# A change to a kernel

A Trainium2 kernel in raw Bass. Each change is traced through the code before it is run; then its result is given, and at the end why.

## The inputs

From the reference program:

~~~python
D_MODEL = 1024
BATCH = 1
SEQ = 512
DEPTH = 2
GRID_W = 64
CTX_LEN = 256
EPS = 1e-6
F_MIN = 1e-6
A_HEAD_DIM = 128
A_HEADS = D_MODEL // (2 * A_HEAD_DIM)
A_WIDTH = A_HEADS * A_HEAD_DIM
HGRN_CHUNK = 64
B_GROUPS = 4
B_WIDTH = D_MODEL - A_WIDTH
B_GROUP_DIM = B_WIDTH // B_GROUPS
B_CHUNK = 128
EV_IN = 5 * A_WIDTH + 2 * B_WIDTH
C_WIDTH = D_MODEL // 4
C_GROUPS = 4
C_GROUP_DIM = C_WIDTH // C_GROUPS
MLA_V_DIM = 128
MLA_HEADS = (D_MODEL - C_WIDTH) // MLA_V_DIM
MLA_NOPE = 128
MLA_ROPE = 64
MLA_QK = MLA_NOPE + MLA_ROPE
Q_LORA = 384
KV_LORA = 256
OD_IN = C_WIDTH + Q_LORA + KV_LORA + MLA_ROPE
ROPE_THETA = 10000.0
ATTN_BLOCK = 128
D_FF = 2816
CONV_W = 3
DEPTH_2 = 1
DN_HEADS = 8
DN_DK = 128
DN_DV = 128
DN_QK_WIDTH = DN_HEADS * DN_DK
DN_WIDTH = DN_HEADS * DN_DV
CONV_K = 4
CHUNK = 64
DIL_CONFIGS = ((128, 1), (512, 4), (2048, 16))
HEADS_PER_GROUP = 4
ATTN_HEADS = HEADS_PER_GROUP * len(DIL_CONFIGS)
ATTN_HEAD_DIM = 64
N_IN = sum(IN_SPLITS)
def setup_inputs(seed=0):
    out = dict(first_inputs(seed))
    for name, value in second_inputs(seed + 1).items():
        if name != "x":
            out[name + "_2"] = value
    return out
def setup_inputs(seed=0):
    import zlib
    import numpy as np
    out = dict(_drawn_inputs(seed))
    spreads = {}
    factors = {'ctx': 6.292,
     'norm_mix_w': 7.522,
     'norm_ffn_w': 6.319,
     'ev_onorm_w': 8.0,
     'ev_vnorm_w': 8.0,
     'ev_bs': 3.466,
     'od_qa_norm_w': 8.0,
     'od_w_qb': 2.769,
     'od_kva_norm_w': 8.0,
     'od_q_norm_w': 8.0,
     'od_k_norm_w': 8.0,
     'ffn_conv_b': 8.0,
     'norm_w_2': 7.359,
     'ada_b_2': 8.0,
     'a_log_2': 2.986,
     'dn_norm_w_2': 8.0,
     'final_norm_w_2': 2.781}
    for name, (base, spread) in spreads.items():
        noise = np.random.default_rng([zlib.crc32(name.encode()), seed]).standard_normal(out[name].shape)
        drawn = base * np.exp(spread * noise) if base else spread * noise
        out[name] = jnp.asarray(drawn.astype(out[name].dtype))
    for name, factor in factors.items():
        out[name] = (out[name] * factor).astype(out[name].dtype)
    return out
~~~

## The kernel

This version passes the check below. Parts that the changes do not touch are left out, as marked.

~~~python
import concourse.bass as bass
from concourse import mybir
from contextlib import ExitStack
F32 = mybir.dt.float32
F32R = mybir.dt.float32r
ALU = mybir.AluOpType
ACT = mybir.ActivationFunctionType
AX = mybir.AxisListType
P = 128
D = 1024
DT = D // P
CTX = 256
LAT = 512
TOK = CTX + LAT
# ... lines 15 to 21 left out
class Core:
    def __init__(self, nc, ctx):
        self.nc = nc
        self.ctx = ctx
        self.spent, self.current = [], []
        self.raw = self.keep("w_raw", [P, 2, RING_W])
        self.whi = self.keep("w_hi", [P, 2, RING_W], F32R)
        self.wlo = self.keep("w_lo", [P, 2, RING_W], F32R)
        self.w_loaded = [ctx.enter_context(nc.semaphore(f"w_loaded{j}")) for j in range(2)]
        self.hi_done = ctx.enter_context(nc.semaphore("w_hi_done"))
        self.lo_done = ctx.enter_context(nc.semaphore("w_lo_done"))
        self.tiles = 0
        self.split_ahead = 0
        self.rstd = self.keep("rstd", [P, TOK])
    def keep(self, name, shape, dt=F32):
        return self.ctx.enter_context(self.nc.sbuf_tensor(name, shape, dt))
# ... lines 38 to 42 left out
    def signals(self, stage, names):
        new = [self.nc.alloc_semaphore(f"{stage}_{n}") for n in names.split()]
        self.current = self.current + new
        return new
# ... lines 47 to 64 left out
class Side:
    def __init__(self, K, c, name, w_t, w_first, first, n, rows, scratch, bias, mod, buffers=None):
        nc = self.nc = K.nc
        self.w_t, self.w_first, self.first, self.n = w_t, w_first, first, n
        self.rows, self.scratch, self.bias, self.mod = rows, scratch, bias, mod
        self.vecs = rows.shape[1]
        self.raw, self.sum = buffers if buffers is not None else (
            c.enter_context(nc.sbuf_tensor(f"{name}_side_raw", [P, 2, D], F32)),
            c.enter_context(nc.sbuf_tensor(f"{name}_side_sum", [P, 2, self.vecs], F32)))
        loaded0, loaded1, self.summed, self.biased = K.signals(
            name, "side_loaded0 side_loaded1 side_summed side_biased")
        self.loaded = [loaded0, loaded1]
    @staticmethod
    def plan(start, n, tiles, phase=0):
# ... lines 79 to 101 left out
class Scaled:
    PAIR = 2
    def __init__(self, K, name, hi, lo, x, segs, scales, waits):
        self.K, self.hi, self.lo, self.x, self.segs, self.scales, self.waits = K, hi, lo, x, segs, scales, waits
        self.first = []
        at = 0
        for a, b, scale, shift in segs:
            at += self.PAIR
            self.first.append(at)
            at += b - a
        self.one_more, self.ready, self.shift_hi, self.hi_done, self.lo_done = K.signals(
            name, "one_more scale_ready shift_hi hi_done lo_done")
# ... lines 114 to 117 left out
        pair, last = self.PAIR, self.first[-1]
# ... lines 119 to 160 left out
class Flow:
    def __init__(self, K, c, name, w, n, kt, rhs_hi, rhs_lo, t0, T, on_act, on_dve, nxt, extra="", side=None,
# ... lines 163 to 165 left out
        self.K, self.name, self.w, self.n, self.kt, self.T, self.t0 = K, name, w, n, kt, T, t0
        self.nxt, self.side, self.rms_of, self.after, self.parts = nxt, side, rms_of, after, parts
        self.hi, self.lo = ([t[:, k, :] for k in range(kt)] if not isinstance(t, list) else t
                            for t in (rhs_hi, rhs_lo))
# ... lines 170 to 180 left out
        self.mm_done, self.free, self.more = names[0], names[1:a + 1], names[a + 1:]
        if rms_of is not None:
            self.square = square if square is not None else c.enter_context(
                nc.sbuf_tensor(f"{name}_square", [P, 3, T], F32))
            self.rms_ps = (rms_ps if rms_ps is not None else c.enter_context(
                nc.psum_tensor(f"{name}_rms_ps", [P, 1024], F32)))[:, 1024 - T:1024]
# ... lines 187 to 196 left out
        K.split_ahead = self.then
# ... lines 198 to 235 left out
        K, n = self.K, self.n
# ... lines 237 to 245 left out
        K, nc = self.K, self.K.nc
# ... lines 247 to 281 left out
        K, nc = self.K, self.K.nc
# ... lines 283 to 318 left out
        K, nc = self.K, self.K.nc
# ... lines 320 to 375 left out
def product(K, name, w, n, kt, rhs_hi, rhs_lo, t0, T, on_act, on_dve, nxt, extra="", side=None, rms_of=None,
            busy=0):
# ... lines 378 to 400 left out
def copy_out(K, dst, func, others=()):
# ... lines 402 to 414 left out
def model_norm(K, name, x, t0, T, mods, hi=None, lo=None, plain=None, work=None,
               rows=None, given=True):
# ... lines 417 to 419 left out
    with ExitStack() as c:
        if work is None:
            work = c.enter_context(nc.sbuf_tensor(f"{name}_work", [P, DT, T], F32))
# ... lines 423 to 427 left out
        with K.block() as block:
# ... lines 429 to 450 left out
            def _(sp):
                if rows is not None:
                    sp.dma_start(rows[0], rows[1]).then_inc(rows_in, 16)
# ... lines 454 to 493 left out
        last = g.K.nc.scalar.activation(dst[:, a:b], dst[:, a:b], ACT.Identity, bias=g.K.shift[:, i % 2, v:v + 1])
    last.then_inc(signal, 1)
def times_roots(g, dve, dst, i):
    K, nc = g.K, g.K.nc
# ... lines 498 to 510 left out
class FeedForward:
    def __init__(self, K, c, name, x, t0, T, scaled, w_up, w_down, conv_w, conv_b, gates, nxt, acc, first,
                 hid_hi, hid_lo, pairs, side, plans, makes, square, rms_ps):
        self.K, self.T, self.conv_w, self.conv_b = K, T, conv_w, conv_b
# ... lines 515 to 597 left out
class Arena:
    def __init__(self, nc, name):
        self.nc, self.name, self.base = nc, name, nc.sbuf_base
    def at(self, n, offset, shape, dt=F32):
        return self.nc.alloc_sbuf_tensor_at(f"{self.name}_{n}", shape, dt, offset=self.base + offset)
A_HEADS = 4
# ... lines 604 to 607 left out
class Bounds:
    def __init__(self, K, c, lb_cols):
        self.nc, self.lb_cols = K.nc, lb_cols
        self.lb = c.enter_context(K.nc.sbuf_tensor("gf_lb", [P, 5, 2 * A_HEADS], F32))
        self.up, self.e_done, self.p_inv, self.p_done, self.lb_done, self.ready = K.signals(
            "gf", "logits_up e_done p_inv p_done lb_done one_minus")
# ... lines 614 to 628 left out
class Start:
    GROUPS = DT // 2
    def __init__(self, K, A, x, col, cols, mod, scale, h_hi, h_lo, raw, square, weights, rows, rms_ps, row_ps, turn_ps,
                 row):
        self.nc = K.nc
        self.K, self.A, self.x, self.cols, self.mod, self.scale = K, A, x, cols, mod, scale
        self.c, self.bias, self.norm_w = col("c"), col("ada_b0"), col("norm_mix0")
        self.h_hi, self.h_lo, self.raw, self.square, self.weights, self.rows = h_hi, h_lo, raw, square, weights, rows
        self.rms_ps, self.row_ps, self.turn_ps, self.row = rms_ps, row_ps, turn_ps, row
        G = self.GROUPS
        self.x_in = K.signals("st", " ".join(f"x_in{m}" for m in range(G)))
        self.ada_in = [K.signals("st", " ".join(f"ada_in{g}_{m}" for m in range(4))) for g in range(G)]
        (self.cols_in, self.ident_in, self.rest_in, self.rows_in, self.silu_done, self.ones_set, self.squared, self.added,
         self.total, self.logged, self.rooted, self.summed, self.copied, self.turned, self.modded, self.ready,
         self.scaled, self.hi_done, self.lo_done, self.rows_done) = K.signals(
            "st", "cols_in ident_in rest_in rows_in silu_done ones_set squared added total logged rooted summed copied "
            "turned modded ready scaled hi_done lo_done rows_done")
        self.segs = [(0, CTX, 1), (CTX, TOK, 0)]
        K.split_ahead = 2
    def sp(self, sp):
        K, A = self.K, self.A
# ... lines 650 to 663 left out
        sp.dma_start(self.rows[0], self.rows[1]).then_inc(self.rows_in, 16)
        sp.dma_start(K.ones64[:, :], A["ones64"]).then_inc(self.rest_in, 16)
        sp.wait_ge(self.rest_in, 16)
    def act(self, act):
        K, nc, x = self.K, self.nc, self.x
# ... lines 669 to 709 left out
        nc.scalar.activation(self.rows[0], self.rows[0], ACT.Silu).then_inc(self.rows_done, 1)
    def dve(self, dve):
        K, nc, x, mod = self.K, self.nc, self.x, self.mod
# ... lines 713 to 761 left out
    def pe(self, pe):
        K, nc = self.K, self.nc
        c = self.c.rearrange("p (k v) -> p k v", v=2)
        def rows(g, pieces):
# ... lines 766 to 806 left out
def even_projections(K, w, h_hi, h_lo, q, v, z, lb_cols, side, nxt, make_start):
# ... lines 808 to 810 left out
    with ExitStack() as c:
        bounds = Bounds(K, c, lb_cols)
        acc = [c.enter_context(nc.psum_tensor(f"qvz_acc{j}", [P, 1024], F32)) for j in range(2)]
# ... lines 814 to 888 left out
class Recurrence:
    def __init__(self, K, c, q, v, z, masks, masks_in, work, taken):
        nc = self.nc = K.nc
        self.K, self.q, self.v, self.z, self.masks_in = K, q, v, z, masks_in
# ... lines 893 to 903 left out
        self.k, self.S, self.state = ([taken(f"{n}{d}", 1, work)[:, 0, :] for d in range(2)]
                                      for n in ("k", "S", "state"))
        self.kt = taken("kt", 1, work)[:, 0, :]
        self.eb_end = [c.enter_context(nc.sbuf_tensor(f"gl_eb_end{d}", [P, H], F32)) for d in range(2)]
        bank = [c.enter_context(nc.psum_tensor(f"gl_bank{m}", [P, 512], F32)) for m in range(4)]
        self.ps_s, self.ps_u, self.ps_o = bank[0:2], bank[2], bank[3]
# ... lines 910 to 1089 left out
    def pe(self, pe):
# ... lines 1091 to 1130 left out
        def scores(n, half):
# ... lines 1132 to 1134 left out
            if n:
                pe.wait_ge(self.merged, 5 * (n - 1) + 2 * half + 2)
# ... lines 1137 to 1149 left out
class ChunkMix:
    HALF = TOK // 2
    TURNS = 12
    def __init__(self, K, c, ws_in, bs_in, weights, out, work, taken):
        nc = self.nc = K.nc
        self.K, self.out, self.weights, self.ws_in, self.bs_in = K, out, weights, ws_in, bs_in
        W = B_GROUPS * CHUNK
        self.ws = taken("ws", 1, work)[:, 0, :]
        self.bs = taken("bs", 1, work)[0:1, 0, :]
        gb = taken("gb", 3, work).rearrange("p a b -> p (a b)")
        self.gb = [gb[:, j * TOK:(j + 1) * TOK] for j in range(2)]
        rest = taken("sq", 3, work).rearrange("p a b -> p (a b)")
        self.sq = self.vt = rest[:, 0:TOK]
        self.roots = rest[:, TOK:2 * TOK]
        self.ps = c.enter_context(nc.psum_tensor("cm_ps", [P, 512], F32))
        (self.loaded, self.squared, self.summed, self.logged, self.rooted, self.normed, self.turned, self.vt_in,
         self.mixed, self.mix_out, self.gated) = K.signals(
            "cm", "loaded squared summed logged rooted normed turned vt_in mixed mix_out gated")
    def half(self, t, a):
# ... lines 1169 to 1180 left out
        at, _, width = f.banks[part]
# ... lines 1182 to 1195 left out
    def act(self, act, f):
        nc, K, H = self.nc, self.K, self.HALF
        for g in range(B_GROUPS):
# ... lines 1199 to 1215 left out
            for a in range(2):
                yield
                act.wait_ge(self.turned, 2 * g + a + 1)
                nc.scalar.activation(self.half(self.vt, a), self.ps[:, 0:H], ACT.Copy).then_inc(self.vt_in, 1)
# ... lines 1220 to 1225 left out
        nc, K, H = self.nc, self.K, self.HALF
# ... lines 1227 to 1277 left out
def recurrence_and_mix(K, A, h_hi, h_lo, q, v, z, y_mlp, weights, x, nxt):
    nc = K.nc
    with ExitStack() as c:
        W = A_HEADS * CHUNK
        rest = c.enter_context(nc.sbuf_tensor("ev_rest", [P, 17, W], F32))
        rows = x[:, :, :].rearrange("p a t -> p (a t)").rearrange("p (r w) -> p r w", w=W)
        free = {"x": rows, "rest": rest[:, :, :]}
        at = {"x": 0, "rest": 0}
# ... lines 1286 to 1293 left out
        flow = Flow(K, c, "uv", A["ev_uv"], 2 * B_GROUPS, DT, h_hi, h_lo, 0, TOK,
                    [(0, cm.gelus)], [(2, cm.gate)],
                    nxt, acc=[c.enter_context(nc.psum_tensor(f"uv_acc{j}", [P, 512], F32)) for j in range(3)], parts=2)
        flow_times = even(flow.slots, 0, 196)
        mix_times = []
        for g in range(B_GROUPS):
            done = flow_times[(g + 1) * DT - 1]
# ... lines 1301 to 1317 left out
class GatedReadout:
    TURNS = 8
    def __init__(self, K, c, o, g, weights, y_mlp, hi, lo):
        nc = self.nc = K.nc
        self.K, self.o, self.g, self.weights, self.y_mlp, self.hi, self.lo = K, o, g, weights, y_mlp, hi, lo
        self.sq = c.enter_context(nc.sbuf_tensor("gr_sq", [P, 2, TOK], F32))
        self.roots = c.enter_context(nc.sbuf_tensor("gr_roots", [P, TOK], F32))
        self.ps = [c.enter_context(nc.psum_tensor(f"gr_ps{j}", [P, 1024], F32)) for j in range(2)]
        (self.squared, self.total, self.logged, self.rooted, self.normed, self.gated, self.hi_done,
         self.mlp_hi) = K.signals("gr", "squared total logged rooted normed gated hi_done mlp_hi")
# ... lines 1328 to 1387 left out
def layer0(K, nc, A, x, x_back, col, cols, mods, mod0, scale1, y_hi, y_lo):
    E = Arena(nc, "st")
# ... lines 1390 to 1392 left out
    with ExitStack() as even_:
# ... lines 1394 to 1397 left out
        with ExitStack() as hctx:
            h_hi, h_lo = ev("h_hi", [P, DT, TOK], F32R, hctx), ev("h_lo", [P, DT, TOK], F32R, hctx)
            with ExitStack() as ac:
                v, z = ev("v", [P, H, TOK], F32, ac), ev("z", [P, 2 * H, TOK], F32, ac)
                with ExitStack() as rc:
                    rows = ev("rows", [P, 3, D], F32, rc)
# ... lines 1404 to 1441 left out
def middle(K, nc, A, x, col, mods, mods1, mod1, scale1, scale2, E, y_hi, y_lo, od):
# ... lines 1443 to 1448 left out
    rows, scratch = E.at("rows", E.ROWS, [P, 2, D]), E.at("scratch", E.ROWS + 8 * D, [P, D])
    raw, sums = E.at("side_raw", E.ROWS + 12 * D, [P, 2, D]), E.at("side_sum", E.ROWS + 20 * D, [P, 2, 2])
    K.shift = E.at("shift", E.ROWS + 20 * D + 32, [P, 2, 2])
    sq = E.at("sq", E.HID, [P, 2, 3, TOK])
    both = [(0, CTX, 1), (CTX, TOK, 0)]
    with ExitStack() as c:
        acc = [c.enter_context(nc.psum_tensor(f"mid_acc{j}", [P, 1024], F32)) for j in range(2)]
        rms_ps = c.enter_context(nc.psum_tensor("mid_rms_ps", [P, 1024], F32))
# ... lines 1457 to 1472 left out
        kv, fq, q_hi, q_lo = (od[n] for n in ("kv", "fq", "q_hi", "q_lo"))
# ... lines 1474 to 1489 left out
        at, times = 0.0, []
# ... lines 1491 to 1496 left out
        with K.block() as block:
            @block.sync
            def _(sp):
                sp.dma_start(rows[:, :, :], A["c_rows"]).then_inc(rows_in, 16)
# ... lines 1501 to 1506 left out
            def _(act):
                act.wait_ge(rows_in, 16)
                nc.scalar.activation(rows[:, :, :], rows[:, :, :], ACT.Silu).then_inc(rows_done, 1)
# ... lines 1510 to 1519 left out
class Columns:
    def __init__(self, widths):
        self.at, self.width = {}, 0
        for name, width in widths:
            self.at[name] = (self.width, width)
            self.width += width
# ... lines 1526 to 1544 left out
def program(nc, A, out, taps):
    with ExitStack() as ctx:
        K = Core(nc, ctx)
        K.ident = K.keep("ident", [P, P])
        K.ones = K.keep("ones", [P, P])
        K.ones64 = K.keep("ones64", [P, P])
        K.eps = K.keep("eps", [P, 1])
# ... lines 1552 to 1563 left out
        E = Arena(nc, "mid")
# ... lines 1565 to 1568 left out
        y_hi, y_lo = (E.at(f"y_{part}", end - (2 - m) * DT * TOK * 4, [P, DT, TOK], F32R)
                      for m, part in enumerate(("hi", "lo")))
        od, at = {}, end
# ... lines 1572 to 1578 left out
MLA_HEADS = 6
MLA_SCALE = float(128 + 64) ** -0.5
class Norms:
    TURNS = 3
    def __init__(self, K, name):
        self.K, self.nc, self.name = K, K.nc, name
        (self.squared, self.total, self.logged, self.rooted, self.normed, self.hi_done, self.split) = K.signals(
            name, "squared total logged rooted normed hi_done split")
    def begin(self, c, jobs, sq, roots):
        self.jobs, self.sq, self.roots = jobs, sq, roots
# ... lines 1589 to 1596 left out
    def at(self, j):
        T = self.width(j)
        return [(1024 - T, T - LAT), (512, LAT)] if T > LAT else [(512, T)]
    def dve(self, dve):
        nc, n = self.nc, len(self.jobs)
        for j in range(n + 2):
            if 2 <= j and self.jobs[j - 2][5]:
                dve.wait_ge(self.hi_done, self.parts_by[j - 2])
                hi, lo = self.jobs[j - 2][5]
                for m, tile in enumerate(self.jobs[j - 2][0]):
                    nc.vector.tensor_tensor(lo[m], tile, hi[m].bitcast(F32), ALU.subtract).then_inc(self.split, 1)
            if j < n:
                tiles, weights, ones, scale, waits, parts, _ = self.jobs[j]
# ... lines 1610 to 1617 left out
            if 1 <= j <= n:
                dve.wait_ge(self.rooted, j)
                for tile, weight in zip(self.jobs[j - 1][0], self.jobs[j - 1][1]):
# ... lines 1621 to 1626 left out
    def pe(self, pe):
        nc, n = self.nc, len(self.jobs)
        for j in range(n + 2):
            yield
            if j < n:
                tiles, weights, ones, scale, waits, parts, _ = self.jobs[j]
# ... lines 1633 to 1635 left out
                T = self.width(j)
# ... lines 1637 to 1645 left out
    def act(self, act):
        nc, n = self.nc, len(self.jobs)
        for j in range(n + 2):
            yield
            yield
            if j < n:
                T = self.width(j)
# ... lines 1653 to 1656 left out
                nc.scalar.activation(roots, self.ps[:, 1024 - T:1024], ACT.Ln, bias=self.K.eps[:, 0:1],
                                     scale=self.jobs[j][3]).then_inc(self.logged, 1)
                act.wait_ge(self.logged, j + 1)
                nc.scalar.activation(roots, roots, ACT.Exp, scale=-0.5).then_inc(self.rooted, 1)
            if 1 <= j <= n and self.jobs[j - 1][5]:
                act.wait_ge(self.normed, j)
                for tile, hi in zip(self.jobs[j - 1][0], self.jobs[j - 1][5][0]):
                    nc.scalar.activation(hi, tile, ACT.Copy).then_inc(self.hi_done, 1)
            yield
class Fourier:
    NT = LAT // P
    def __init__(self, K, c, src, dft_c, dft_t, hi, lo, ft, chan):
        nc = self.nc = K.nc
        self.src, self.dft_c, self.dft_t, self.hi, self.lo = src, dft_c, dft_t, hi, lo
        self.fc = c.enter_context(nc.sbuf_tensor("ft_c", [P, 2 * P], F32))
        self.ft, self.chan = ft, chan
        self.ps_c = c.enter_context(nc.psum_tensor("ft_psc", [P, 512], F32))
        self.ps_y = c.enter_context(nc.psum_tensor("ft_psy", [P, 512], F32))
        self.loaded, self.by_channel, self.taken, self.done, self.hi_done, self.lo_done = K.signals(
            "ft", "loaded by_channel taken done hi_done lo_done")
        self.slots = 2 * self.NT + 2 * self.NT + 2
# ... lines 1678 to 1680 left out
    def pe(self, pe):
# ... lines 1682 to 1691 left out
        for f in range(2):
# ... lines 1693 to 1695 left out
            for n in range(NT):
# ... lines 1697 to 1700 left out
                if n == NT - 1:
                    last.then_inc(self.done, 1)
# ... lines 1703 to 1705 left out
    def act(self, act):
# ... lines 1707 to 1712 left out
        for f in range(2):
            for _ in range(NT):
                yield
            act.wait_ge(self.done, f + 1)
# ... lines 1717 to 1719 left out
    def dve(self, dve):
        for _ in range(3 * self.NT):
            yield
        for f in range(2):
            dve.wait_ge(self.hi_done, f + 1)
            self.nc.vector.tensor_tensor(self.lo[:, f, :], self.ps_y[:, :], self.hi[:, f, :].bitcast(F32),
# ... lines 1726 to 1728 left out
class Rotate:
    TURNS = 3
    def __init__(self, K, c, jobs, table, swap):
        nc = self.nc = K.nc
        self.jobs, self.table, self.swap = jobs, table, swap
        self.tab = c.enter_context(nc.sbuf_tensor("ro_tab", [P, 2, LAT], F32))
        self.sw = c.enter_context(nc.sbuf_tensor("ro_sw", [P, P], F32))
        self.other = c.enter_context(nc.sbuf_tensor("ro_other", [P, LAT], F32))
        self.ps = c.enter_context(nc.psum_tensor("ro_ps", [P, 512], F32))
        self.loaded, self.swapped, self.by_sin, self.by_cos, self.done = K.signals(
            "ro", "loaded swapped by_sin by_cos done")
# ... lines 1740 to 1742 left out
    def pe(self, pe):
        pe.wait_ge(self.loaded, 32)
        for i, (tile, waits) in enumerate(self.jobs):
# ... lines 1746 to 1752 left out
    def dve(self, dve):
        nc = self.nc
        for i, (tile, waits) in enumerate(self.jobs):
            yield
            if i:
                dve.wait_ge(self.done, i)
            dve.wait_ge(self.swapped, i + 1)
            nc.vector.tensor_tensor(self.other[:, :], self.ps[:, :], self.tab[:, 1, :], ALU.mult).then_inc(self.by_sin, 1)
# ... lines 1761 to 1764 left out
            nc.vector.tensor_tensor(tile, tile, self.other[:, :], ALU.add).then_inc(self.done, 1)
            yield
class ByToken(Flow):
    def __init__(self, K, c, name, w, n, k_pieces, width, hi, lo, T, dst, nxt, acc, after, dst_free):
        self.k_pieces, self.width, self.dst, self.dst_free = k_pieces, width, dst, dst_free
        self.blocks = T // P
        super().__init__(K, c, name, w, n, k_pieces * width // P, [hi], [lo], 0, width,
                         [(turn - self.kt_of(k_pieces, width), lambda act, f, i, p=turn - 1: self.take(act, i, p))
                          for turn in range(1, T // P)] + [(0, lambda act, f, i: self.take(act, i, T // P - 1))],
                         [], nxt, acc=acc, parts=T // P, after=after)
        self.hi, self.lo = hi, lo
# ... lines 1776 to 1784 left out
    def pe(self, pe):
        K, nc = self.K, self.K.nc
        for i in range(self.n):
            for p in range(self.blocks):
# ... lines 1789 to 1793 left out
                tok = slice(p * P, (p + 1) * P)
                for k in range(self.k_pieces):
                    cols = slice(k * self.width, (k + 1) * self.width)
                    for part, (left, right) in enumerate([(self.hi, K.whi), (self.lo, K.whi), (self.hi, K.wlo)]):
                        last = nc.tensor.matmul(self.out(m)[:, 0:self.width], left[:, k, tok], right[:, (self.g0 + i) % 2, cols],
                                                start=(k == 0 and part == 0),
                                                stop=(k == self.k_pieces - 1 and part == 2))
                last.then_inc(self.mm_done, 1)
                yield
# ... lines 1803 to 1810 stand in the diff
        self.n = MLA_HEADS * self.NQ
        def sb(n, shape):
            return c.enter_context(nc.sbuf_tensor("la_" + n, shape, F32))
        self.nmax, self.bias, self.total, self.inv = (sb(n, [P, 2]) for n in ("nmax", "bias", "total", "inv"))
        self.ps_s = [c.enter_context(nc.psum_tensor(f"la_ps_s{j}", [P, 1024], F32))[:, 256:1024] for j in range(2)]
        self.ps_t = c.enter_context(nc.psum_tensor("la_ps_t", [P, 1024], F32))
        self.ps_o = [c.enter_context(nc.psum_tensor(f"la_ps_o{j}", [P, 512], F32)) for j in range(2)]
        (self.scored, self.max_done, self.bias_done, self.exp_done, self.inv_done, self.normed, self.turned,
         self.pt_in, self.o_done, self.hi_done, self.lo_done) = K.signals(
            "la", "scored max_done bias_done exp_done inv_done normed turned pt_in o_done hi_done lo_done")
    def pe(self, pe):
# ... lines 1822 to 1835 stand in the diff
            if u:
                pe.wait_ge(self.pt_in, u)
            for k in range(NK):
                last = nc.tensor.transpose(self.ps_t[:, k * P:(k + 1) * P], self.probs[:, u % 2, k * P:(k + 1) * P],
                                           self.K.ident[:, :])
            last.then_inc(self.turned, 1)
        def read_out(u):
            h, n = u // NQ, u % NQ
            pe.wait_ge(self.pt_in, u + 1)
            if n == 0 and h >= 2:
                pe.wait_ge(self.lo_done, h - 1)
            for k in range(NK):
                last = nc.tensor.matmul(self.ps_o[h % 2][:, n * P:(n + 1) * P], self.vt[:, k, h * P:(h + 1) * P],
                                        self.pt[:, u % 2, k * P:(k + 1) * P], start=(k == 0), stop=(k == NK - 1))
# ... lines 1850 to 1860 left out
    def dve(self, dve):
        nc = self.nc
        def maximum(u):
# ... lines 1864 to 1867 left out
            nc.vector.tensor_reduce(self.nmax[:, j:j + 1], self.ps_s[j], AX.X, ALU.max).then_inc(self.max_done, 1)
# ... lines 1869 to 1871 left out
        def divide(u):
# ... lines 1873 to 1876 left out
            nc.vector.tensor_scalar(self.probs[:, j, :], self.probs[:, j, :], self.inv[:, j:j + 1], None,
                                    ALU.mult).then_inc(self.normed, 1)
        def lower(h):
            dve.wait_ge(self.hi_done, h + 1)
            nc.vector.tensor_tensor(self.lo[:, h, :], self.ps_o[h % 2][:, :], self.hi[:, h, :].bitcast(F32),
# ... lines 1882 to 1892 left out
        lower(MLA_HEADS - 1)
    def act(self, act):
        nc, NK = self.nc, self.NK
        def exp(u):
# ... lines 1897 to 1900 left out
            nc.scalar.activation(self.probs[:, j, :], self.ps_s[j], ACT.Exp, bias=self.bias[:, j:j + 1],
                                 scale=MLA_SCALE, accum_out=self.total[:, j:j + 1]).then_inc(self.exp_done, 1)
        def turned_out(u):
            act.wait_ge(self.turned, u + 1)
            nc.scalar.activation(self.pt[:, u % 2, :], self.ps_t[:, 0:NK * P], ACT.Copy).then_inc(self.pt_in, 1)
# ... lines 1906 to 1912 left out
            if u + 2 < self.n:
                exp(u + 2)
            if u > self.NQ and (u - 1) % self.NQ == 0:
                upper(u // self.NQ - 1)
        upper(MLA_HEADS - 1)
def layer1(K, nc, A, x, col, mods, scale2, od, y_hi, y_lo):
    with ExitStack() as odd:
        def sb(n, shape, dt=F32, where=odd):
            return where.enter_context(nc.sbuf_tensor("od_s_" + n, shape, dt))
        kv, fq, q_hi, q_lo, kv_hi, kv_lo = (od[n] for n in ("kv", "fq", "q_hi", "q_lo", "kv_hi", "kv_lo"))
# ... lines 1923 to 1928 stand in the diff
        ft = vt[:, :, :].rearrange("p a t -> p (a t)")[:, 0:2 * DT // 2 * LAT].rearrange(
            "p (m n t) -> p m n t", m=2, t=LAT)
        with ExitStack() as c:
            acc = [c.enter_context(nc.psum_tensor(f"opj_acc{j}", [P, 512], F32)) for j in range(3)]
            four_ = Fourier(K, c, four, A["dft_c"], A["dft_t"], y_hi, y_lo, ft, x[:, :, 0:CTX])
# ... lines 1934 to 1939 stand in the diff
                at, _, width = f.banks[part]
                f.took(nc.scalar.activation(kn[:, i, at:at + width], f.out(m)[:, 0:width], ACT.Copy), m)
            f2 = Flow(K, c, "okb", A["od_kb"], MLA_HEADS, 2, kv_hi, kv_lo, 0, TOK,
                      [(-1, lambda act, f, i: keys(act, f, i, 0)), (0, lambda act, f, i: keys(act, f, i, 1))], [],
                      (A["od_vb"], 6), acc=acc, parts=2, after=f1, then=2,
                      ready=[[(norms.split, k + 1)] for k in range(2)])
            f3 = ByToken(K, c, "ovb", A["od_vb"], 2, 2, 3 * P, kv_hi, kv_lo, TOK,
                         lambda p, i: vt[:, p, i * 3 * P:(i + 1) * 3 * P], (A["od_out"], DT), acc, f2,
                         (four_.done, 2))
            qn, kw, kva = col("q_nope"), col("k_nope"), col("kva_norm")
            q_pe = col("q_pe")
            jobs = [([kv[:, m, :] for m in range(2)], [kva[:, m:m + 1] for m in range(2)], K.ones, 1.0 / 256, [],
                     ([kv_hi[:, m, :] for m in range(2)], [kv_lo[:, m, :] for m in range(2)]), kn[:, 0:2, :]),
                    ([kv[:, 2, :]], [col("k_pe")], K.ones64, 1.0 / 64, [], None, None)]
            jobs += [([q[:, m, :]], [qn[:, m:m + 1]], K.ones, 1.0 / P, [f1.freed(m)], None, None) for m in range(6)]
            jobs += [([q[:, m, :]], [q_pe[:, m - 6:m - 5]], K.ones64, 1.0 / 64, [f1.freed(m)], None, None)
                     for m in range(6, 9)]
            jobs += [([kn[:, m, :]], [kw[:, m:m + 1]], K.ones, 1.0 / P, [f2.freed(2 * m), f2.freed(2 * m + 1)],
                      None, None) for m in range(MLA_HEADS)]
            norms.begin(c, jobs, area[:, 6:8, :].unsqueeze(2), rest)
            ro = Rotate(K, c, [(kv[:, 2, CTX:TOK], [(norms.normed, 2)])] + [
# ... lines 1961 to 1963 left out
            for j in range(len(jobs) - 2):
                times += even(3, (j + 1.6) * step, (j + 2.6) * step)
            last = len(jobs) - 2 + 1.6
            times += even(6, last * step, (last + 2) * step)
            end3 = 15 * step
            order = merged(even(f1.slots, 0, 10 * step), even(f2.slots, 9 * step, 16 * step),
                           even(f3.slots, end3, end3 + 3 * 8.5), times, even(four_.slots, 2 * step, 11 * step),
                           even(3, 9.5, 14) + even(9, 10.4 * step, 14 * step))
            with K.block() as block:
                @block.sync
                def _(sp):
                    four_.sp(sp)
# ... lines 1976 to 1981 stand in the diff
                    weave(order, f1.act(act), f2.act(act), f3.act(act), norms.act(act), four_.act(act), iter(()))
                @block.vector
                def _(dve):
                    weave(order, f1.dve(dve), f2.dve(dve), f3.dve(dve), norms.dve(dve), four_.dve(dve),
                          ro.dve(dve))
                @block.tensor
# ... lines 1988 to 1994 stand in the diff
                def _(act):
                    la.act(act)
                @block.vector
                def _(dve):
                    la.dve(dve)
                @block.tensor
                def _(pe):
                    la.pe(pe)
def late(K, nc, A, x, col, mods, scale2, mod2, y_hi, y_lo):
    E = Arena(nc, "late")
    pairs, rows = E.at("pairs", 0, [P, 3, LAT]), E.at("rows", 12 * LAT, [P, 1, D])
    raw, scratch = E.at("side_raw", 12 * LAT + 4 * D, [P, 2, D]), E.at("scratch", 12 * LAT + 12 * D, [P, D])
    sums = E.at("side_sum", 12 * LAT + 16 * D, [P, 2, 1])
    K.shift = E.at("shift", 12 * LAT + 16 * D + 32, [P, 2, 2])
    h_at, W = 12 * LAT + 16 * D + 64, Scaled.columns(LAT)
    h_hi, h_lo = (E.at(f"h_{part}", h_at + m * DT * W * 4, [P, DT, W], F32R) for m, part in enumerate(("hi", "lo")))
    hid_at = h_at + 2 * DT * W * 4
    hid = [E.at(f"hid_{part}", hid_at + m * FH * LAT * 4, [P, FH, LAT], F32R) for m, part in enumerate(("hi", "lo"))]
    hid_hi, hid_lo = ([t[:, k, :] for k in range(FH)] for t in hid)
    with ExitStack() as c:
        acc = [c.enter_context(nc.psum_tensor(f"late_acc{j}", [P, 1024], F32)) for j in range(2)]
        rms_ps = c.enter_context(nc.psum_tensor("late_rms_ps", [P, 1024], F32))
        unread = c.enter_context(nc.psum_tensor("late_unread", [P, 512], F32))[:, 0:P]
        side = Side(K, c, "f1", A["ada2_t"], 0, 0, 24, rows[:, :, :], scratch[:, :], col("ada_b_2"), mod2, (raw, sums))
        rows_in, rows_done = K.signals("f1", "rows_in rows_done")
        s0 = Scaled(K, "s2", h_hi, h_lo, x, [(CTX, TOK, scale2[:, 0, :], mods(3, 0))],
                    [(scale2[:, 0, :], col("norm_ffn1"), mods(4, 0))], [])
        oo = Flow(K, c, "oo", A["od_out"], DT, DT, y_hi, y_lo, 0, LAT, [], add_gated(K, x, [(CTX, TOK, mods(2, 0))], CTX),
                  (A["up1"], DT), rms_of=x, acc=acc, then=2, makes=s0, square=pairs, rms_ps=rms_ps)
        ff = FeedForward(K, c, "f1", x, CTX, LAT, s0, A["up1"], A["down1"], col("conv_w1"), col("conv_b1"),
                         [(CTX, TOK, mods(5, 0))], ((A["dn_qkv"], DT), 1), acc, oo, hid_hi, hid_lo, pairs, side,
# ... lines 2026 to 2028 left out
        at, times = 0.0, []
# ... lines 2030 to 2034 left out
        with K.block() as block:
            @block.sync
            def _(sp):
                sp.dma_start(rows[:, :, :], A["c2_rows"]).then_inc(rows_in, 16)
# ... lines 2039 to 2044 left out
            def _(act):
                act.wait_ge(rows_in, 16)
                nc.scalar.activation(rows[:, :, :], rows[:, :, :], ACT.Silu).then_inc(rows_done, 1)
# ... lines 2048 to 2056 left out
def layout1(np, I, A, blocks):
# ... lines 2058 to 2061 left out
    qb = I["od_w_qb"][0].reshape(384, MLA_HEADS, 192)
    A["od_qb"] = blocks(np.concatenate([qb[:, :, :P].reshape(384, -1), qb[:, :, P:].reshape(384, -1)], axis=1))
    kvb = I["od_w_kvb"][0].reshape(256, MLA_HEADS, 2, P)
# ... lines 2065 to 2067 left out
    two = np.kron(np.eye(2), np.ones((64, 64)))
# ... lines 2069 to 2090 left out
class NormPieces:
    def __init__(self, K, name, x, scale, norm_w, mod_scale, shift, work, hi, lo):
        self.K, self.nc, self.x, self.scale, self.norm_w, self.mod_scale = K, K.nc, x, scale, norm_w, mod_scale
        self.shift, self.work, self.hi, self.lo = shift, work, hi, lo
        self.ready, self.scaled, self.hi_done, self.lo_done = K.signals(name, "ready scaled hi_done lo_done")
# ... lines 2096 to 2102 left out
    def dve(self, dve):
        nc = self.nc
        def lower(k):
            dve.wait_ge(self.hi_done, k + 1)
            nc.vector.scalar_tensor_tensor(out=self.lo[:, k, :], in0=self.work[:, k, :], scalar=self.shift[:, k:k + 1],
# ... lines 2108 to 2112 left out
        for k in range(DT):
            nc.vector.scalar_tensor_tensor(out=self.work[:, k, :], in0=self.x[:, k, CTX:TOK],
                                           scalar=self.scale[:, k:k + 1], in1=self.K.rstd[:, CTX:TOK], op0=ALU.mult,
# ... lines 2116 to 2119 left out
class Projections:
    def __init__(self, K, c, w, h_hi, h_lo, ab, dst, taps_w, a_log, dt_bias, by_token, nxt, ready):
        nc = self.nc = K.nc
        self.K, self.ab, self.dst, self.taps_w = K, ab, dst, taps_w
        self.a_log, self.dt_bias, self.by_token = a_log, dt_bias, by_token
        def sb(n, shape):
            return c.enter_context(nc.sbuf_tensor("dq_" + n, shape, F32))
        self.src, self.conv = sb("src", [P, 2, 3 + LAT]), sb("conv", [P, 2, LAT])
        self.sq, self.roots = sb("sq", [P, 2, LAT]), sb("roots", [P, self.Q, LAT])
        self.z, self.e_log = sb("z", [DN_HEADS, 7, LAT]), sb("elog", [DN_HEADS, 2])
        acc = [c.enter_context(nc.psum_tensor(f"dq_acc{j}", [P, LAT], F32)) for j in range(2)]
        self.ps = c.enter_context(nc.psum_tensor("dq_ps", [P, self.Q * LAT], F32))
        self.ps_t = c.enter_context(nc.psum_tensor("dq_ps_t", [P, LAT], F32))
        self.unread = c.enter_context(nc.psum_tensor("dq_unread", [P, 512], F32))[:, 0:P]
        self.flow = Flow(K, c, "dq", w, 25, DT, h_hi, h_lo, 0, LAT, [(0, self.take), (5, self.silu)],
                         [(0, self.convolve)], nxt, "conv0 conv1 conv2 conv3 silu_done", acc=acc,
                         ready=ready)
        (self.padded, self.squared, self.total, self.logged, self.rooted, self.normed) = K.signals(
            "l2", "padded squared total logged rooted normed")
        (self.shifted, self.folded, self.tail, self.up, self.back, self.lost, self.inv, self.kept, self.ln_up,
         self.soft, self.rate, self.neg_rate, self.pos, self.summed, self.g_done, self.b_done,
         self.turned) = K.signals("dg", "shifted folded tail up back lost inv kept ln_up soft rate neg_rate pos "
                                  "summed g_done b_done turned")
# ... lines 2143 to 2311 left out
class Fills:
    def __init__(self, full, empty, per_turn, emptied_per_turn=None):
        self.full, self.empty = full, empty
        self.per_turn, self.emptied = per_turn, emptied_per_turn or per_turn
# ... lines 2316 to 2320 left out
def delta_rule(K, qkv, by_token, consts, join_masks, spare, cst, make_flow):
    nc = K.nc
    H, W, NL = DN_HEADS, GH * P, len(JOINS)
    TURNS = LAT // CHUNK
    with ExitStack() as c:
# ... lines 2326 to 2328 left out
        upto, after, upto_scaled = cst[:, 0, :], cst[:, 1, :], cst[:, 2, :]
        S = [[sb(f"{n}{G}", [P, W]) for G in range(NG)] for n in
             ("low", "attn", "grow", "lowt", "part", "x", "xt", "kend", "state")]
# ... lines 2332 to 2338 left out
        bank = [[c.enter_context(nc.psum_tensor(f"dr_bank{n}{G}", [P, 512], F32)) for n in range(3)] + [shared]
                for G in range(NG)]
# ... lines 2341 to 2368 left out
        def in_order(begin, product_in, change, finish):
            def half(G, s, between):
# ... lines 2371 to 2624 left out
class Dilated:
    TURNS = 10
    def __init__(self, K, c, g, qkv, mask, out, lse):
        nc = self.nc = K.nc
        self.K, self.g, self.qkv, self.mask, self.o, self.lse = K, g, qkv, mask, out, lse
        self.NB = NB = LAT // P
        self.WB = 2 * P if g == 0 else P
        self.WS = WS = NB * self.WB
        self.slots = 2 * self.TURNS
        def sb(n, shape):
            return c.enter_context(nc.sbuf_tensor(f"da{g}_{n}", shape, F32))
        self.msk = sb("msk", [P, WS])
        self.qs, self.ks, self.vs, self.vt = (sb(n, [P, LAT]) for n in ("qs", "ks", "vs", "vt"))
        self.p, self.pt = sb("p", [P, 2, WS]), sb("pt", [P, 2, WS])
        self.nmax, self.den, self.inv, self.lcol = (sb(n, [P, 2, NB]) for n in ("nmax", "den", "inv", "lcol"))
        self.lrow = sb("lrow", [P, 2, NB, 64])
        self.ps_s = [c.enter_context(nc.psum_tensor(f"da{g}_ps_s{r}", [P, WS], F32)) for r in range(2)]
        self.ps_v = self.ps_l = c.enter_context(nc.psum_tensor(f"da{g}_ps_v", [P, 512], F32))
        self.ps_o = c.enter_context(nc.psum_tensor(f"da{g}_ps_o", [P, 512], F32))
        (self.loaded, self.qk_in, self.v_in, self.v_turned, self.vt_in, self.scored, self.scaled, self.maxed,
         self.less, self.exp_done, self.sums, self.inverted, self.normed, self.logged, self.lsum, self.rows,
         self.p_turned, self.pt_in, self.o_done, self.l_done, self.taken_l, self.turn_done) = K.signals(
            f"da{g}", "loaded qk_in v_in v_turned vt_in scored scaled maxed less exp_done sums inverted normed logged "
            "lsum rows p_turned pt_in o_done l_done taken_l turn_done")
# ... lines 2649 to 2671 left out
    def act(self, act):
        nc, NB = self.nc, self.NB
        for u in range(2):
# ... lines 2675 to 2683 left out
            nc.scalar.activation(self.vt[:, :], self.ps_v[:, :], ACT.Copy).then_inc(self.vt_in, 1)
# ... lines 2685 to 2694 left out
            for r in range(2):
                act.wait_ge(self.p_turned, 2 * u + r + 1)
                nc.scalar.activation(self.pt[:, r, :], self.ps_s[r][:, :], ACT.Copy).then_inc(self.pt_in, 1)
                act.wait_ge(self.lsum, 2 * u + r + 1)
                nc.scalar.activation(self.lrow[:, r, :, :], self.lcol[:, r, :].unsqueeze(2).to_broadcast([P, NB, 64]),
                                     ACT.Copy).then_inc(self.rows, 1)
# ... lines 2701 to 2750 left out
    def pe(self, pe):
        nc, K, g, NB, WB = self.nc, self.K, self.g, self.NB, self.WB
# ... lines 2753 to 2755 left out
        for u in range(2):
# ... lines 2757 to 2765 left out
            for b in range(NB):
                first = b if g else max(b - 1, 0)
                spans = [(b * WB, b * P)] if g else [(b * WB, first * P), (b * WB + P, b * P)]
                for col, key in spans:
                    for r in range(2):
                        half = slice(64 * r, 64 * r + 64)
# ... lines 2772 to 2801 left out
            pe.wait_ge(self.rows, 2 * u + 2)
# ... lines 2803 to 2828 left out
class Weighed:
    def __init__(self, K, out, lse, z, hi, lo, top, tot):
        self.nc, self.K = K.nc, K
        self.z, self.hi, self.lo, self.top, self.tot, self.slots = z, hi, lo, top, tot, 7
        (self.m1, self.m2, self.less, self.e_done, self.t1, self.t2, self.log_done, self.inv, self.gated,
         self.weighed, self.normed, self.silu_done, self.hi_out) = K.signals(
            "wg", "m1 m2 less e_done t1 t2 log_done inv gated weighed normed silu_done hi_out")
        self.g3 = [lse[:, 2 * g:2 * g + 2, :] for g in range(3)]
        self.o3 = [out[:, 2 * g:2 * g + 2, :] for g in range(3)]
# ... lines 2838 to 2893 left out
class NormedReadout:
# ... lines 2895 to 2897 left out
    def __init__(self, K, c, o, z, weights, hi, lo):
        nc, Q = K.nc, self.Q
        self.nc, self.K, self.o, self.z, self.weights, self.hi, self.lo = nc, K, o, z, weights, hi, lo
        self.sq = c.enter_context(nc.sbuf_tensor("no_sq", [P, 2, LAT], F32))
        self.roots = c.enter_context(nc.sbuf_tensor("no_roots", [P, Q, LAT], F32))
        self.ps = c.enter_context(nc.psum_tensor("no_ps", [P, 6 * LAT], F32))
        (self.squared, self.total, self.logged, self.rooted, self.normed, self.gated, self.hi_out, self.lo_done,
         self.silu_done) = K.signals("no", "squared total logged rooted normed gated hi_out lo_done silu_done")
# ... lines 2906 to 2982 left out
def second(K, nc, A, out, x, col, mods, scale1):
    with ExitStack() as body:
# ... lines 2985 to 3006 left out
        with ExitStack() as rd:
            o_hi, o_lo = sb("o_hi", [P, DT, LAT], F32R, rd), sb("o_lo", [P, DT, LAT], F32R, rd)
            with ExitStack() as c:
                r = NormedReadout(K, c, o, z, col("dn_norm"), o_hi, o_lo)
                acc = [c.enter_context(nc.psum_tensor(f"dp0_acc{j}", [P, LAT], F32)) for j in range(2)]
# ... lines 3012 to 3106 left out
def rest(K, nc, A, out, x, col, mods1, mod2, mods2, scale1, scale2, od):
    with ExitStack() as c:
        y_hi, y_lo = (c.enter_context(nc.sbuf_tensor(n, [P, DT, LAT], F32R)) for n in ("od_y_hi", "od_y_lo"))
# ... lines 3110 to 3121 left out
    at = w[:, 4112:4112 + 4 * 768].reshape(D, 4, 3, 256)
# ... lines 3123 to 3136 left out
    before = np.where(t >= r, 0, off)
# ... lines 3138 to 3142 left out
def layout0(np, A):
    qg, vz = A["ev_qg"], A["ev_vz"]
    half = A_HEADS * P
# ... lines 3146 to 3163 left out
    tiles = [m for g in range(DT // 2) for m in (DT + 2 * g, DT + 2 * g + 1, 2 * g, 2 * g + 1)]
# ... lines 3165 to 3169 left out
def _layout(np, I):
# ... lines 3171 to 3191 left out
    for name, tiles in pick.items():
# ... lines 3193 to 3200 left out
        same = s_ // size == t_ // size
# ... lines 3202 to 3209 left out
    qn, kn = I["od_q_norm_w"][0], I["od_k_norm_w"][0]
# ... lines 3211 to 3245 left out
~~~

## The check

Each version is built for the chip and then run in the instruction-level simulator with its race detector on. The run must end, and the outputs must be finite and agree with the reference within bounds. A version can fail by a data race, a semaphore race, a deadlock, NaN or inf, wrong values, a read of memory that it has not written, or a refusal by the build. The simulator fills memory that was never written with NaN and refuses most reads of bytes that still belong to an earlier tile. The race detector takes semaphore waits and drains, with what follows from them, as order. Queue order serves between TensorE's matmuls and transposes, except in the row-tile case below; on another engine it does not order a compute instruction's write after an earlier compute instruction's read, whatever the distance. It also counts as data races, when nothing orders them, two engines on one PSUM bank and 32-partition quadrant, reads included; two matmuls from different row tiles of one tiling mode into one bank and quadrant; and two Pool instructions in which different Q7 cores both read or both write the same 16 partitions, the cores being counted from each operand's start partition. A wait on an engine's compute instruction covers its earlier compute instructions. Most reads of SBUF or PSUM bytes last written under another tensor's name are refused, padding included.

## Change 1, to the kernel above

~~~diff
--- before.py
+++ after.py
@@ -1803,8 +1803,9 @@
         for k in range(self.kt):
             yield
 class LatentAttention:
-    def __init__(self, K, c, q, kn, kp, vt, hi, lo, probs, pt):
+    def __init__(self, K, c, q, q_other, kn, kp, vt, hi, lo, probs, pt):
         nc = self.nc = K.nc
+        self.q_other = q_other
         self.K, self.q, self.kn, self.kp, self.vt, self.hi, self.lo = K, q, kn, kp, vt, hi, lo
         self.probs, self.pt = probs, pt
         self.NQ, self.NK = LAT // P, TOK // P
@@ -1822,14 +1823,16 @@
         nc, NQ, NK = self.nc, self.NQ, self.NK
         def score(u):
             h, n = u // NQ, u % NQ
-            half = slice(64 * (h % 2), 64 * (h % 2) + 64)
+            half, other = (slice(64 * e, 64 * e + 64) for e in (h % 2, 1 - h % 2))
             qs = slice(n * P, (n + 1) * P)
             if u >= 2:
                 pe.wait_ge(self.exp_done, u - 1)
             for a, b in ((0, CTX), (CTX, TOK)):
                 nc.tensor.matmul(self.ps_s[u % 2][:, a:b], self.q[:, h, qs], self.kn[:, h, a:b], start=True, stop=False)
-                last = nc.tensor.matmul(self.ps_s[u % 2][:, a:b], self.q[half, MLA_HEADS + h // 2, qs],
-                                        self.kp[half, a:b], start=False, stop=True)
+            for a, b, rows, q in ((0, CTX, half, self.q[:, MLA_HEADS:, :]), (CTX, 2 * CTX, other, self.q_other),
+                                  (2 * CTX, TOK, half, self.q[:, MLA_HEADS:, :])):
+                last = nc.tensor.matmul(self.ps_s[u % 2][:, a:b], q[rows, h // 2, qs], self.kp[rows, a:b],
+                                        start=False, stop=True, skip_group_check=True)
             last.then_inc(self.scored, 1)
         def turn(u):
             pe.wait_ge(self.normed, u + 1)
@@ -1923,6 +1926,7 @@
         area = sb("area", [P, DT, TOK])
         qa, four = fq[:, 0:3, :], fq[:, 3:5, :]
         q = area[:, 0:6, :].rearrange("p a t -> p (a t)").rearrange("p (a t) -> p a t", t=LAT)
+        q_other = q_hi[:, :, :].bitcast(F32)
         kn = sb("kn", [P, MLA_HEADS, TOK])
         vt = sb("vt", [P, TOK // P, MLA_HEADS * P])
         rest = qa.rearrange("p a t -> p (a t)").rearrange("p (a t) -> p a t", t=TOK)
@@ -1934,6 +1938,7 @@
             f1 = Flow(K, c, "oqb", A["od_qb"], 9, 3, q_hi, q_lo, 0, LAT, copy_out(K, q, ACT.Copy), [],
                       (A["od_kb"], 2), acc=acc, then=2)
             norms = Norms(K, "oqk")
+            q_moved, = K.signals("oq", "q_moved")
             def keys(act, f, i, part):
                 m = 2 * i + part
                 act.wait_ge(f.mm_done, m + 1)
@@ -1976,6 +1981,11 @@
                     ro.sp(sp)
                     for f in (f1, f2, f3):
                         weave([], f.sp(sp))
+                    sp.wait_ge(ro.done, len(ro.jobs))
+                    for e in range(2):
+                        sp.dma_start(q_other[64 * e:64 * e + 64, :, :], q[64 - 64 * e:128 - 64 * e, MLA_HEADS:, :]).then_inc(
+                            q_moved, 16)
+                    sp.wait_ge(q_moved, 32)
                 @block.scalar
                 def _(act):
                     K.log_and_exp()
@@ -1988,7 +1998,7 @@
                 def _(pe):
                     weave(order, f1.pe(pe), f2.pe(pe), f3.pe(pe), norms.pe(pe), four_.pe(pe), ro.pe(pe))
         with ExitStack() as c:
-            la = LatentAttention(K, c, q, kn, kv[:, 2, :], vt, y_hi[:, 2:DT, :], y_lo[:, 2:DT, :],
+            la = LatentAttention(K, c, q, q_other, kn, kv[:, 2, :], vt, y_hi[:, 2:DT, :], y_lo[:, 2:DT, :],
                                  area[:, 6:8, :], rest)
             with K.block() as block:
                 @block.scalar
~~~

### Trace

1. The hunks, in order.
 - Hunk 1: `LatentAttention.__init__` takes and stores `q_other`; no memory is touched.
 - Hunk 2: `score` splits the rope product from two matmuls into three, over columns 0:256, 256:512 and 512:768 of `ps_s[u % 2]`. The middle one takes rows `other` of `q_other` and `kp`. `skip_group_check=True` is added.
 - Hunk 3: `q_other` is a float32 view of `q_hi`.
 - Hunk 4: a semaphore `q_moved` is allocated.
 - Hunk 5: the sync engine waits on `ro.done`, copies two 64-partition halves of `q[:, 6:, :]` into `q_other`, and waits for `q_moved` at 32.
 - Hunk 6: `q_other` is passed to `LatentAttention`.

2. Hunks 1 and 6, arguments. The signature is `(K, c, q, q_other, kn, kp, ...)` and the call passes `q, q_other, kn, kv[:, 2, :]`. The positions agree.

3. Hunk 3, shape and name. `f1` runs with 3 contraction tiles over `q_hi`, with T = LAT = 512, so the view needs indices 0..2 and 512 columns. `score` reads `h // 2`, which runs 0, 0, 1, 1, 2, 2, and `qs` ends at 4·128 = 512. Both stay inside. The tensor's dim 1 is set in a left-out line, but `f1`'s use gives at least 3, and the DMA source `q[:, MLA_HEADS:, :]` has 9 − 6 = 3. The bitcast keeps the tensor `q_hi`, so the bytes are written and read under one tensor's name. No new space is taken.

4. Hunk 5, contents. For e = 0 the copy is `q_other[0:64] <- q[64:128]`; for e = 1 it is `q_other[64:128] <- q[0:64]`. For h = 0, `half` is 0:64 and `other` is 64:128, so `q_other[64:128]` holds q rows 0:64, which is head 0's rope part. For h = 5, `half` is 64:128 and `other` is 0:64, and `q_other[0:64]` holds q rows 64:128. Does `kp` hold the same key in both halves? The old code used `kp[half]` with `half` alternating between heads while there is a single rope key, so both halves must carry it. The values are as intended.

5. Hunk 5, is `q_hi` still being read when the copies overwrite it? `f1`'s matmuls read `q_hi` for tiles 0..8. The norm jobs for tiles 6..8 carry `f1.freed(m)`, meaning that their products have been evacuated. Rotation of the q tiles comes after their norms, although the left-out job list hides the exact waits. `.then_inc(self.done, 1)` occurs once per job, so `sp.wait_ge(ro.done, len(ro.jobs))` is met by the last rotation, which sits downstream of `f1`'s last matmul. The overwrite is therefore ordered after the matmul reads, and the source is ordered after its last write through the VectorE increment.

6. Hunk 5, does the sync engine hang or return early? The wait stands after all weight loads of `f1`, `f2` and `f3` have been issued, so rotation does not need anything the sync engine has yet to send. The two copies share `q_moved` and add 16 each; the wait is for 32, the full sum, so no intermediate count is relied upon. The Trainium skill's DMA page on why a DMA increments by 16 says that only the complete count means the data has landed, and 32 is complete for both. The next block's reads follow that wait and the boundary between blocks. Hunk 4's `q_moved, =` unpacks a list of one.

7. Hunk 2, PSUM placement. `ps_s[j]` is `[P, 1024]` float32 with view `[:, 256:1024]`. One bank holds 512 float32. `ps_s` takes 2 × 2 banks, `ps_t` 2 and `ps_o` 2 × 1, which is 8 in all, the whole PSUM, so each pair starts on a bank boundary. View columns 0:256 are tensor columns 256:512, in the first bank. View columns 256:768 are tensor columns 512:1024, exactly the second bank. The new segments 256:512 and 512:768 are therefore the two halves of that same second bank.

8. Hunk 2, accumulation. The two K = 128 matmuls with `start=True` go first, one per bank; each clears the bits of its bank and sets those of its columns. The later `start=False` pieces land on set bits and add. For u = 0: columns 0:256 get nope plus rope, 256:512 get nope plus the swapped rope, 512:768 get nope plus rope. No later `start=True` clears a partial sum in either bank. The arithmetic closes.

9. Hunk 2, operand rules. Both operands start at the same partition, 0 or 64, with 64 rows, as the old rope matmuls did. Output widths are 256 each. The definition behind `skip_group_check` is not printed, so nothing is built on it.

10. Hunk 2, order between neighbours. Do the second and third rope matmuls collide? At u = 0, h = 0:
 - rope piece 1: rows 0:64, first bank;
 - rope piece 2: rows 64:128, second bank;
 - rope piece 3: rows 0:64, second bank.
 
 Pieces 2 and 3 each use a 64-row tile, but at row positions 64 and 0. Both write 128 output partitions, hence all four quadrants, of one bank. Between them stands no wait: `score` waits only on `exp_done` at its head, and only for u >= 2, while `last.then_inc(self.scored, 1)` follows piece 3. The skill's PSUM page states that different row tiles are not able to access one PSUM bank at the same time and that software must synchronise them; disjoint columns do not help. Queue order does not serve across row tiles under the check.

11. Does something in the old form already have this pattern? Formerly both rope matmuls of a unit used `half`, one row tile, in different banks; a change of h comes with the other `ps_s` buffer, and a buffer's next use waits on `exp_done`. The K = 128 matmuls are not another row tile of the 64-row mode. So adjacency of two row tiles in one bank is new.

12. How often? With u = 5, h = 1, piece 2 uses rows 0:64 and piece 3 rows 64:128, again in one bank. At the last unit, u = 23, h = 5, the same holds. Every unit has the pair, on every schedule.

13. Weighing: the copies, the aliasing of `q_hi` and the accumulated values hold up on the printed lines. The certain fault is the unordered pair of row tiles in the second bank of `ps_s`, met first at u = 0. The forecast is a data race in the form of a PSUM bank conflict between TensorE instructions.

Verdict before the run: it fails with a data race (chance of passing: 4 in 100).

### Result

The version failed with a data race.

~~~text
PsumBankConflict: PSUM bank conflict (core 0): PE WRITE(la_ps_s0) and the earlier PE WRITE(la_ps_s0) both use PSUM bank 1, partitions 0-31, and nothing orders them: the earlier instruction is PE instruction #6324 and engine PE is only synchronized with PE instructions through #6320. PSUM collision: two Tensor Engine matmuls from different row tiles (stationary operands at SBUF partitions 64 and 0, tiling mode 64x128) write the same PSUM bank quadrant (partitions 0-127 and 0-127) without ordering. The PE array runs different row tiles of one tiling mode concurrently; on trn2 this is NRT error 1004 (PSUM_COLLISION) at 4 or more fp32 columns per matmul and silently wrong sums at 1-2 columns.
Prior Instruction I-11999 :  PE Matmult out=[dt.float32@la_ps_s0_set+512:[[1024, 128], [1, 256]]] in=[dt.float32@mid_od_kv_51_set+149248:[[2304, 64], [1, 256]], dt.float32@mid_od_q_hi_53_set+98304:[[1536, 64], [1, 128]]] start_tensor_calc=False stop_tensor_calc=True tile_size=(64, 128) tile_position=(64, 0) 
Current Instruction I-12000 :  PE Matmult out=[dt.float32@la_ps_s0_set+768:[[1024, 128], [1, 256]]] in=[dt.float32@mid_od_kv_51_set+2048:[[2304, 64], [1, 256]], dt.float32@od_s_area_set+3072:[[6144, 64], [1, 128]]] start_tensor_calc=False stop_tensor_calc=True tile_size=(64, 128) tile_position=(0, 0)  update:S[la_scored]++1
~~~

## Trying a fix

Step 10 found it: prior I-11999, row tile 64, writes la_ps_s0 from column 512; current I-12000, row tile 0, from 768, both in bank 1, unordered. Each bank needs one row tile: splitting at CTX alone gives bank 0 to `other`, bank 1 to `half`, without a wait.

~~~diff
--- before.py
+++ after.py
@@ -1830,6 +1830,5 @@
             for a, b in ((0, CTX), (CTX, TOK)):
                 nc.tensor.matmul(self.ps_s[u % 2][:, a:b], self.q[:, h, qs], self.kn[:, h, a:b], start=True, stop=False)
-            for a, b, rows, q in ((0, CTX, half, self.q[:, MLA_HEADS:, :]), (CTX, 2 * CTX, other, self.q_other),
-                                  (2 * CTX, TOK, half, self.q[:, MLA_HEADS:, :])):
+            for a, b, rows, q in ((0, CTX, other, self.q_other), (CTX, TOK, half, self.q[:, MLA_HEADS:, :])):
                 last = nc.tensor.matmul(self.ps_s[u % 2][:, a:b], q[rows, h // 2, qs], self.kp[rows, a:b],
                                         start=False, stop=True, skip_group_check=True)
~~~

The 64-row tiles now write different banks: view columns 0:256 and 256:768. Reuse of a buffer still waits on `exp_done`, and `scored` still follows the last piece. The width of 512 fills one bank exactly, and the copied q rows match the swapped `kp` rows. What remains open is whether the race hid wrong contents in `q_other`, through left-out rotation lines; steps 4 to 6 make that unlikely. Chance of passing: 90 in 100.

The patched version stopped with an error in the simulator.

~~~text
RuntimeError: Attempt to read from psum tensor la_ps_s0 but that data is in the middle of an accumulation group. 
~~~

### A second try, on top of the first

The bank conflict is no longer reported: the first try's cause was right, and a second fault that it hid now shows. The message says that `la_ps_s0` is read inside an accumulation group; it names no instruction, but in the printed code the reader after `scored` is likely the `tensor_reduce` in `maximum`. The products over 0:CTX and CTX:TOK open a group each with `start=True, stop=False`. The only `stop=True` stands on the rope matmuls, to which the change added `skip_group_check=True`; likely this keeps them out of the group bookkeeping, so neither group is closed. The repair has to let them close the groups. With pieces that match the opened column ranges the flag has no purpose; removing it restores the old rope arguments and keeps the two row tiles adjacent.

~~~diff
--- before.py
+++ after.py
@@ -1832,5 +1832,5 @@
             for a, b, rows, q in ((0, CTX, other, self.q_other), (CTX, TOK, half, self.q[:, MLA_HEADS:, :])):
                 last = nc.tensor.matmul(self.ps_s[u % 2][:, a:b], q[rows, h // 2, qs], self.kp[rows, a:b],
-                                        start=False, stop=True, skip_group_check=True)
+                                        start=False, stop=True)
             last.then_inc(self.scored, 1)
         def turn(u):
~~~

Each rope matmul now ends, under the check, the group of exactly the columns that its product opened, as in the passing kernel. The new condition is that two groups are open at once; they lie in different banks, so neither `start=True` clears the other's bits. The row tiles keep separate banks. What remains is a check that may refuse two open groups in one tensor, or wrong contents of `q_other`; both seem unlikely. Chance of passing: 87 in 100.

The patched version passed the check.

The run confirms that the patch cures the bank conflict; between the tries the flag alone changed, so its removal ended the second refusal. How it hid the closing `stop=True`, and which instruction read, stay guesses at unprinted lines. The passing run covers the copies and the `q_hi` alias but isolates neither. The three-piece split is given up; `other` still serves 256 of 768 columns, next to `half`. The patched version was not run on a chip.

## Why change 1 failed

Two rules decide the case. Two row tiles of one tiling mode may not write one PSUM bank and quadrant without order between them, even at disjoint columns. That comes from the check and from the Trainium skill's PSUM page. Formerly both rope matmuls of a unit used `half`, one row tile, in different banks.

The second rule is the simulator's: a group opened with `start=True, stop=False` has to be seen closed before its columns are read. The old kernel closed each group with a rope matmul without the flag, over the same columns. The change put the flag on all of its rope matmuls, the only ones in `score` with `stop=True`.

A chip would meet the first fault: the page measured error 1004 at four or more columns, and these matmuls have 256 (not run here). The second is a matter of the simulator's bookkeeping, since that page measured no effect of `last_mm` on hardware.

The trace in hindsight. Step 10 decided the first fault. Step 7's bank split and total recount correctly: 4 + 2 + 2 = 8 banks.

Step 9 set `skip_group_check` aside because its definition is not printed, and step 13 weighed the change without it. That left the second fault unseen: step 8 followed the bits of the hardware, but not the group that the simulator keeps open until a `stop=True` that it counts.

Step 5 leaned on left-out lines for the waits of the rotation jobs, and step 4 inferred the duplicate key in both halves of `kp` from the old code. The patched version keeps the copies, the `q_hi` alias and the swapped halves and passes, which settles those doubts for the simulator.

To carry over. When a change splits matmuls so that neighbours take stationary operands from different row positions, map each output to its PSUM bank and quadrants; even at disjoint columns, two row tiles of one tiling mode that write one bank and quadrant need order between them, such as a wait or a drain, or else separate banks or quadrants. Question a flag that skips a check on the matmuls that are to close the groups.
